# A change to a kernel

A Trainium2 kernel in Tile. Each change is traced through the code before it is run; then its result is given, and at the end why.

## The inputs

From the reference program:

~~~python
D_MODEL = 1024
BATCH = 1
SEQ = 256
DEPTH = 2
HEAD_DIM = 64
ROPE_DIM = HEAD_DIM // 4
ROPE_THETA = 500000.0
NORM_EPS = 1e-6
NEG_INF = -1e30
FORCE_SCORE = 1e6
MOBA_HEADS = D_MODEL // (2 * HEAD_DIM)
MOBA_BLOCK = 256
MOBA_TOPK = 3
MOBA_QCHUNK = 32
DIFF_HEADS = D_MODEL // (4 * HEAD_DIM)
DIFF_VDIM = 2 * HEAD_DIM
DIFF_QCHUNK = 128
MOBA_W = MOBA_HEADS * HEAD_DIM
DIFF_QK_W = DIFF_HEADS * 2 * HEAD_DIM
DIFF_V_W = DIFF_HEADS * DIFF_VDIM
EVEN_IN = 3 * MOBA_W + 2 * DIFF_QK_W + DIFF_V_W
EVEN_MIX = MOBA_W + DIFF_V_W
NSA_HEADS = D_MODEL // HEAD_DIM
NSA_GROUP = 4
NSA_KV_HEADS = NSA_HEADS // NSA_GROUP
CMP_BLOCK = 32
CMP_STRIDE = 16
CMP_HIDDEN = 256
SLC_BLOCK = 64
SLC_TOPN = 16
WINDOW = 512
NSA_QCHUNK = 16
NSA_Q_W = NSA_HEADS * HEAD_DIM
NSA_KV_W = NSA_KV_HEADS * HEAD_DIM
ODD_IN = NSA_Q_W + 6 * NSA_KV_W + 3 * NSA_HEADS
ODD_MIX = NSA_Q_W
MOE_GROUPS = 4
MOE_PER_GROUP = 4
MOE_EXPERTS = MOE_GROUPS * MOE_PER_GROUP
MOE_TOPK = 2
MOE_FF = 256
DEPTH_2 = 1
def setup_inputs(seed=0):
    out = dict(first_inputs(seed))
    for name, value in second_inputs(seed + 1).items():
        if name != "x":
            out[name + "_2"] = value
    return out
def setup_inputs(seed=0):
    import zlib
    import numpy as np
    out = dict(_drawn_inputs(seed))
    spreads = {}
    factors = {'norm1_g': 8.0,
     'norm2_g': 3.541,
     'ev_lambda': 8.0,
     'ev_subln_g': 6.379,
     'od_cmp_pos': 5.244,
     'od_cmp_b1': 8.0,
     'od_cmp_b2': 27.39,
     'moe_bg': 6.619,
     'moe_be': 8.0,
     'b_mod_2': 3.979,
     'conv_b_2': 5.006,
     'd_skip_2': 5.72,
     'ssd_norm_w_2': 6.205,
     'forget_b_2': 25.776,
     'b_router_group_2': 18.442,
     'b_router_expert_2': 56.318,
     'ln2_b_2': 2.822}
    for name, (base, spread) in spreads.items():
        noise = np.random.default_rng([zlib.crc32(name.encode()), seed]).standard_normal(out[name].shape)
        drawn = base * np.exp(spread * noise) if base else spread * noise
        out[name] = jnp.asarray(drawn.astype(out[name].dtype))
    for name, factor in factors.items():
        out[name] = (out[name] * factor).astype(out[name].dtype)
    return out
~~~

## The kernel

This version passes the check below. Parts that the changes do not touch are left out, as marked.

~~~python
import math
from contextlib import ExitStack, contextmanager
import concourse.bass as bass
import concourse.tile as tile
from concourse import mybir
from concourse.masks import make_identity
from concourse._compat import with_exitstack
F32 = mybir.dt.float32
F32R = mybir.dt.float32r
BF16 = mybir.dt.bfloat16
I32 = mybir.dt.int32
AF = mybir.ActivationFunctionType
OP = mybir.AluOpType
AX = mybir.AxisListType
ET = mybir.EngineType
P = 128
D = 1024
NT = 2
KB = D // P
HD = 64
NE = 16
CAP = 64
NEG = -1e30
NORM_EPS = 1e-6
LN_EPS = 1e-5
ALPHA = 2.0 ** 0.25
LAMBDA_INIT = 0.8 - 0.6
MORE_MAX = NT * P * 2 // (CAP + 1)
EXTRA_AT = 8
MIX_CAP = (10, 22, 34)
MOE_AT = (14, 27, 36)
LATER_AT = 12
GN = 4
ADA_PE = range(36)
NRING = 9
NLATE = 4
LATE_END = 4
GELU_C = math.sqrt(2.0 / math.pi)
@with_exitstack
def transformer_kernel(ctx: ExitStack, tc: tile.TileContext, A, out, stages=None):
    nc = tc.nc
    PE, ACT, DVE, POOL = nc.tensor, nc.scalar, nc.vector, nc.gpsimd
    def on(s):
        return stages is None or s in stages
    cp = ctx.enter_context(tc.tile_pool(name="cp", bufs=1))
    ring = ctx.enter_context(tc.tile_pool(name="ring", bufs=NRING))
    keep = ctx.enter_context(tc.tile_pool(name="keep", bufs=1))
    ps = ctx.enter_context(tc.tile_pool(name="ps", bufs=1, space=bass.MemoryType.PSUM))
    class Phase:
        pool = None
        def tile(self, *a, **k):
            return self.pool.tile(*a, **k)
    wk = Phase()
    @contextmanager
    def phase(name):
        with tc.tile_pool(name=name, bufs=1) as p:
            wk.pool = p
            yield
            wk.pool = None
    def f32(ap):
        return ap.bitcast(F32)
    def mm(o, l, r, start, stop):
        return PE.matmul(o, l, r, start=start, stop=stop, skip_group_check=True)
    def psA(name="pa"):
        return ps.tile([P, 512], F32, tag="pa", name=name, bufs=4)
    def psB(name="pb"):
        return ps.tile([P, 512], F32, tag="pb", name=name, bufs=4)
    def big(shape, dt=F32, name="big"):
        return keep.tile(shape, dt, tag="b8", name=name, bufs=5)
    def mid(shape, dt=F32, name="mid"):
        return wk.tile(shape, dt, tag="b4", name=name, bufs=NMID[0])
    def sml(shape, dt=F32, name="sml"):
        return keep.tile(shape, dt, tag="s", name=name, bufs=6)
    def row(name="row"):
        return keep.tile([P, 512], F32, tag="row", name=name, bufs=3)
    def tiny(shape, dt=F32, name="tiny"):
        return keep.tile(shape, dt, tag="tiny", name=name, bufs=20)
    NMID, NPR = [4], [3]
    late = [0]
    def rtile(name):
        if late[0]:
            late[0] += 1
            if (late[0] - 2) % (NRING + NLATE) >= NRING:
                return wk.tile([P, 2048], F32, tag="w2", name=name, bufs=NLATE)
        return ring.tile([P, 2048], F32, tag="w", name=name)
    def wtile(src, a, b, name="w"):
        step = 2048 // b
        out = []
        for a0 in range(0, a, step):
            n = min(step, a - a0)
            v = rtile(name)[:, :n * b].rearrange("p (a b) -> p a b", b=b)
            nc.sync.dma_start(v, src[:, a0:a0 + n])
            out += [v[:, j] for j in range(n)]
        return out
    ident = cp.tile([P, P], F32, name="ident")
    make_identity(nc, ident)
    identb = cp.tile([P, P], BF16, name="identb")
# ... lines 98 to 100 left out
    maskq = cp.tile([P, P], BF16, name="maskq")
    DVE.tensor_scalar(maskq, diff, 0.0, NEG, op0=OP.is_gt, op1=OP.mult)
    maskt = cp.tile([P, P], BF16, name="maskt")
    DVE.tensor_scalar(maskt, diff, 0.0, NEG, op0=OP.is_lt, op1=OP.mult)
    uinc = cp.tile([P, P], F32, name="uinc")
    DVE.tensor_scalar(uinc, diff, 0.0, None, op0=OP.is_ge)
    ustr = cp.tile([P, P], BF16, name="ustr")
    DVE.tensor_scalar(ustr, diff, 0.0, None, op0=OP.is_gt)
    ones = cp.tile([P, P], F32, name="ones")
    DVE.memset(ones, 1.0)
    mhalf = cp.tile([P, 1], F32, name="mhalf")
    DVE.memset(mhalf, -0.5)
    onesb = cp.tile([P, P], BF16, name="onesb")
    DVE.memset(onesb, 1.0)
    iota_c = cp.tile([P, CAP], F32, name="iota_c")
    POOL.iota(iota_c, pattern=[[1, CAP]], base=0, channel_multiplier=0, allow_small_or_imprecise_dtypes=True)
    iota_e = cp.tile([P, NE], F32, name="iota_e")
    POOL.iota(iota_e, pattern=[[1, NE]], base=0, channel_multiplier=0, allow_small_or_imprecise_dtypes=True)
    more = NT * P // CAP - 1
    iota_x = cp.tile([P, NE, more], F32, name="iota_x")
    POOL.iota(iota_x, pattern=[[-more, NE], [-1, more]], base=NE * more, channel_multiplier=0,
              allow_small_or_imprecise_dtypes=True)
    thr = cp.tile([P, NE, more], F32, name="thr")
    POOL.iota(thr, pattern=[[0, NE], [CAP, more]], base=CAP, channel_multiplier=0,
              allow_small_or_imprecise_dtypes=True)
    rank4 = cp.tile([P, 4], F32, name="rank4")
    POOL.iota(rank4, pattern=[[-1, 4]], base=4, channel_multiplier=0, allow_small_or_imprecise_dtypes=True)
    x = cp.tile([P, NT, D], F32, name="x")
    cT = {}
    def load_c(key, q):
        r = tiny([P, KB], name="craw" + key)
        q.dma_start(r, A[key].rearrange("o (p kb) -> p (o kb)", kb=KB))
        th = tiny([P, KB], name="cth" + key)
        ACT.activation(th, r, AF.Tanh, scale=0.5)
        DVE.scalar_tensor_tensor(th, th, 1.0, r, op0=OP.add, op1=OP.mult)
        t = cp.tile([P, KB, 32], F32, name="ct" + key)
        POOL.memset(t, 0.0)
        DVE.tensor_scalar(t[:, :, 0], th, 0.5, None, op0=OP.mult)
        cT[key] = t
    load_c("c", nc.sync)
    bcol = cp.tile([P, 3, 6, KB], F32, name="bcol")
    gcol = cp.tile([P, 2, 2, KB], F32, name="gcol")
    brow = cp.tile([48, P], F32, name="brow")
    def load_bias(l):
        b = A["ada_b"][l] if l < 2 else A["b_mod_2"][0]
        nc.scalar.dma_start(bcol[:, l], b.rearrange("(v p kb) -> p v kb", v=6, kb=KB))
        for a in range(2):
            nc.scalar.dma_start(brow[16 * l + 8 * a:16 * l + 8 * a + 8],
                                b[(3 * a + 2) * D:(3 * a + 3) * D].rearrange("(j d) -> j d", d=P))
    load_bias(0)
    for i in range(2):
        nc.scalar.dma_start(gcol[:, i], A[("norm1_g", "norm2_g")[i]].rearrange("l (p kb) -> p l kb", kb=KB))
    for t in range(NT):
        nc.scalar.dma_start(x[:, t], A["x"][0, t * P:(t + 1) * P])
    rope = cp.tile([P, NT, 2, 16], F32, name="rope")
    prm = cp.tile([P, P], F32, name="prm")
    convw = cp.tile([P, 80], F32, name="convw")
    wr = cp.tile([P, 3, KB, 20], F32, name="wr")
    br = cp.tile([P, 3, 20], F32, name="br")
    prm_r = sml([P, P], name="prm_r")
    DVE.memset(prm_r, 0.0)
    def load_rest():
        nc.scalar.dma_start(rope, A["rope"].rearrange("(t p) a b -> p t a b", p=P))
        load_c("c_2", nc.scalar)
        load_bias(1)
        load_bias(2)
        nc.scalar.dma_start(prm_r[0:64], A["conv_w_2"][0].rearrange("j (cb p) -> (j cb) p", p=P))
        nc.scalar.dma_start(prm_r[64:80], A["conv_b_2"][0].rearrange("(cb p) -> cb p", p=P))
        nc.scalar.dma_start(prm_r[80:88], A["ssd_norm_w_2"][0].rearrange("(cb p) -> cb p", p=P))
        nc.scalar.dma_start(prm_r[88:120], A["od_cmp_pos"][0].rearrange("k (j h) d -> (k j) (h d)", h=2))
        nc.scalar.dma_start(prm_r[120:121], A["ev_subln_g"])
        nc.scalar.dma_start(prm_r[121:122, 0:64], A["od_cmp_b2"][0, 0:1])
        nc.scalar.dma_start(prm_r[121:122, 64:128], A["od_cmp_b2"][0, 0:1])
        for l in range(3):
            for c0, c1, w, b in ((0, 4, "moe_wg", "moe_bg"), (4, 20, "moe_we", "moe_be")) if l < 2 else \
                    ((0, 4, "w_router_group_2", "b_router_group_2"), (4, 20, "w_router_expert_2", "b_router_expert_2")):
                i = l if l < 2 else 0
                nc.scalar.dma_start(wr[:, l, :, c0:c1], A[w][i].rearrange("(p kb) n -> p kb n", kb=KB))
                nc.scalar.dma_start(br[:, l, c0:c1], A[b][i].partition_broadcast(P))
        pp = psB("pprm")
        PE.transpose(pp[:, :P], prm_r, ident)
        DVE.tensor_copy(prm, pp[:, :P])
        DVE.tensor_scalar(convw, prm[:, 0:80], 0.5, None, op0=OP.mult)
    tasks = []
    def ada_w(l):
        return A["ada_w"][l] if l < 2 else A["w_mod_2"][0]
    def gemv(l, v, hf):
        c0 = v * D + hf * 512
        wt = wtile(ada_w(l)[:, c0:c0 + 512].rearrange("(p kb) n -> p kb n", kb=KB), KB, 512, name="wada")
        acc = row("acc")
        c = cT["c" if l < 2 else "c_2"]
        if done[0] in ADA_PE:
            p = psB("pgemv")
            for k in range(2):
                for j in range(4):
                    mm(p[32 * j:32 * j + 32], c[:, 2 * j + k], wt[2 * j + k], k == 0, k == 1)
            ACT.activation(acc, p, AF.Copy)
        else:
            DVE.tensor_scalar(acc, wt[0], c[:, 0, 0:1], None, op0=OP.mult)
            for kb in range(1, KB):
                DVE.scalar_tensor_tensor(acc, wt[kb], c[:, kb, 0:1], acc, op0=OP.mult, op1=OP.add)
        return acc
    def mod_cols(l, v, name, finish):
        t = cp.tile([P, KB], F32, name="mc" + name)
        def half(hf):
            acc = gemv(l, v, hf).rearrange("q (p kb) -> q kb p", kb=KB)
            p = psB("pmod")
            s = slice(64 * hf, 64 * hf + 64)
            for kb in range(KB):
                mm(p[s, kb:kb + 1], acc[:, kb], ones[:, 0:1], True, True)
            finish(t[s], p[s, :KB], s)
        for hf in range(2):
            tasks.append(lambda hf=hf: half(hf))
        return t
    def mod_shift(l, v, name):
        return mod_cols(l, v, name, lambda o, p, s: DVE.tensor_add(o, p, bcol[s, l, v]))
    def mod_scale(l, v, i, name):
        def finish(o, p, s):
            DVE.scalar_tensor_tensor(o, p, 1.0, bcol[s, l, v], op0=OP.add, op1=OP.add)
            if l < 2:
                DVE.tensor_mul(o, o, gcol[s, i, l])
        return mod_cols(l, v, name, finish)
    def mod_gate(l, v, name, plus):
        out_ = {}
        def half(hf):
            if hf == 0:
                out_["g"] = keep.tile([P, D], F32, tag="gate", name="gate" + name, bufs=2)
            acc = gemv(l, v, hf)
            p = psB("pgate")
            s = slice(hf * 512, (hf + 1) * 512)
            r = 16 * l + 8 * ((v - 2) // 3) + 4 * hf
            mm(p, ones, acc, True, False)
            for j in range(4):
                mm(p[:, j * P:(j + 1) * P], ident[0:48, r + j:r + j + 1].to_broadcast([48, P]), brow, False, j == 3)
            ACT.activation(out_["g"][:, s], p, AF.Copy, bias=plus)
        for hf in range(2):
# ... lines 237 to 240 left out
    def fill(n=1):
        while n > 0 and tasks and done[0] < cap[0]:
            tasks.pop(0)()
            done[0] += 1
            n -= 1
    def fill_to(n):
        cap[0] = max(cap[0], n)
        fill(n - done[0])
    def pow_rstd(o, i, scale, eps):
        DVE.tensor_scalar(o, i, scale, eps, op0=OP.mult, op1=OP.add)
        POOL.tensor_tensor(o, o, mhalf[:, 0:1].to_broadcast(o.shape) if len(o.shape) == 2 else mhalf[:, 0:1, None].to_broadcast(o.shape),
                           op=OP.pow)
    def rms_stats(src):
        ss = tiny([P, NT, 2], name="ss")
        for hf in range(2):
            for t in range(NT):
                ACT.activation(row("junk"), src[:, t, hf * 512:(hf + 1) * 512], AF.Square,
                               accum_out=ss[:, t, hf:hf + 1])
        r = tiny([P, NT], name="rstd")
        DVE.tensor_add(r, ss[:, :, 0], ss[:, :, 1])
        pow_rstd(r, r, 1.0 / D, NORM_EPS)
        return r, None
# ... lines 263 to 275 left out
    def stats(src, kind):
        return (rms_stats if kind == "rms" else ln_stats)(src)
# ... lines 278 to 292 left out
    def split_to(hi, lo, src, eng=None):
        ACT.activation(hi, src, AF.Copy)
        DVE.tensor_sub(lo, src, f32(hi))
    def transposed(xn, k2, ps_):
        p = ps_("ptr")
        for j in range(2):
            for t in range(NT):
                PE.transpose(p[:, j * 256 + t * P: j * 256 + (t + 1) * P], xn[:, t, 2 * k2 + j], ident)
        return p
# ... lines 302 to 320 left out
    def split_w(wv, n, name="ws"):
        hi = keep.tile([P, 512], F32R, tag="whi", name=name + "h", bufs=3)[:, :n]
        lo = keep.tile([P, 512], F32R, tag="wlo", name=name + "l", bufs=3)[:, :n]
        ACT.activation(hi, wv, AF.Copy)
        DVE.tensor_sub(lo, wv, f32(hi))
        return hi, lo
    def projA(h, src, n, kbs, k0=0):
        hi, lo = h
        wt = wtile(src[:, k0:], kbs - k0, n)
        if k0:
            wt = wtile(src[:, :k0], k0, n) + wt
        pt = [psA(f"pA{t}") for t in range(NT)]
        order = [(k0 + i) % kbs for i in range(kbs)]
        for kb in order:
            wh, wl = split_w(wt[kb], n)
            for t in range(NT):
                ts_ = slice(t * P, (t + 1) * P)
                mm(pt[t][:, :n], hi[:, kb, ts_], wh, kb == order[0], False)
                mm(pt[t][:, :n], hi[:, kb, ts_], wl, False, False)
                mm(pt[t][:, :n], lo[:, kb, ts_], wh, False, kb == order[-1])
        return pt
    def projB(h, src, n, small=False):
        hi, lo = h
        if small:
            wv = wk.tile([P, KB, 48], F32, tag="wsm", name="wsm", bufs=1)[:, :, :n]
            for c0, s in src:
                nc.sync.dma_start(wv[:, :, c0:c0 + s.shape[2]], s)
            wt = [wv[:, kb] for kb in range(KB)]
        else:
            wt = wtile(src, KB, n)
        nb = (n + P - 1) // P
        pt = [psA(f"pB{m}")[:, :256] for m in range(nb)]
        for kb in range(KB):
            wh, wl = split_w(wt[kb], n)
            for m in range(nb):
                c = slice(m * P, min(n, (m + 1) * P))
                mo = pt[m][0:c.stop - c.start]
                mm(mo, wh[:, c], hi[:, kb], kb == 0, False)
                mm(mo, wh[:, c], lo[:, kb], False, False)
                mm(mo, wl[:, c], hi[:, kb], False, kb == KB - 1)
        return [pt[m][0:min(P, n - m * P)] for m in range(nb)]
    def w_cols(w, c0, n):
        return w[:, c0:c0 + n].rearrange("(p kb) n -> p kb n", kb=KB)
    def w_nat(w, c0, n):
        return w[:, c0:c0 + n].rearrange("(kb p) n -> p kb n", p=P)
    def out_proj(oT, w, kbs, evac, k0=0):
        for hf in range(2):
            pt = projA(oT, w_nat(w, hf * 512, 512), 512, kbs, k0)
            for t in range(NT):
                evac(t, hf, pt[t])
    def resid(gate_, alpha):
        def f(t, hf, p):
            gate = gate_()
            s = slice(hf * 512, (hf + 1) * 512)
            tmp = row("rtmp")
            DVE.tensor_mul(tmp, p, gate[:, s])
            if alpha == 1.0:
                (POOL if t == 0 else DVE).tensor_add(x[:, t, s], x[:, t, s], tmp)
            else:
                DVE.scalar_tensor_tensor(x[:, t, s], x[:, t, s], alpha, tmp, op0=OP.mult, op1=OP.add)
        def all_(t, hf, p):
            if t is not None:
                return f(t, hf, p)
            for hf in range(2):
                for t in range(NT):
                    f(t, hf, p[t][hf])
        return all_
    def apply_rope(v, t, nh):
        T = v[:, :nh, 0:16]
        a = wk.tile([P, 16, 16], F32, tag="ropa", name="ropa", bufs=1)[:, :nh]
        b = wk.tile([P, 16, 16], F32, tag="ropb", name="ropb", bufs=1)[:, :nh]
        cos = rope[:, t, 0][:, None, :].to_broadcast([P, nh, 16])
        nsin = rope[:, t, 1, 0:8][:, None, :].to_broadcast([P, nh, 8])
        psin = rope[:, t, 1, 8:16][:, None, :].to_broadcast([P, nh, 8])
        POOL.tensor_mul(a, T, cos)
        POOL.tensor_mul(b[:, :, 0:8], T[:, :, 8:16], nsin)
        POOL.tensor_mul(b[:, :, 8:16], T[:, :, 0:8], psin)
        POOL.tensor_add(T, a, b)
    def evac_qk(pt, dst, nh, scale, rope_n):
        for t in range(NT):
            ACT.activation(dst[:, t], pt[t][:, :nh * HD].rearrange("p (h d) -> p h d", d=HD), AF.Copy, scale=scale)
            if rope_n:
                apply_rope(dst[:, t], t, rope_n)
    def evac_v(pt, dst, n):
        for t in range(NT):
            DVE.tensor_copy(dst[:, t], pt[t][:, :n])
    def pair_T(src, npair, name, dst=None):
        if dst is None:
            dst = mid([P, npair, NT * P], name=name)
        for i in range(0, npair, 2):
            p = psB("pqk")
            m = min(2, npair - i)
            for j in range(m):
                for t in range(NT):
                    PE.transpose(p[:, j * 256 + t * P: j * 256 + (t + 1) * P],
                                 src[:, t, 2 * (i + j):2 * (i + j) + 2].rearrange("p h d -> p (h d)"), ident)
            if (i // 2) % 2 == 0:
                ACT.activation(dst[:, i:i + m], p[:, :m * 256].rearrange("p (a b) -> p a b", b=256), AF.Copy)
            else:
                DVE.tensor_copy(dst[:, i:i + m], p[:, :m * 256].rearrange("p (a b) -> p a b", b=256))
        return dst
    def softmax_pair(qa, ka, normalise=True):
        pr = wk.tile([P, 2, 384], F32, tag="pr", name="pr", bufs=NPR[0])
# ... lines 424 to 439 left out
    def scale_p(pr, h, s0, s1):
        DVE.tensor_scalar(pr[:, h, 0:P], pr[:, h, 0:P], s0, None, op0=OP.mult)
        DVE.tensor_scalar(pr[:, h, P:384], pr[:, h, P:384], s1, None, op0=OP.mult)
    evn = [0]
    def prob_T(prh):
        p = psB("ppt")
        for j in range(3):
            PE.transpose(p[:, j * P:(j + 1) * P], prh[:, j * P:(j + 1) * P], ident)
        d = wk.tile([P, 384], F32, tag="prT", name="prT", bufs=4)
        evn[0] += 1
        if evn[0] % 2:
            ACT.activation(d, p[:, :384], AF.Copy)
        else:
            DVE.tensor_copy(d, p[:, :384])
        return d
    def pv(o, v, prT, start=True, stop=True):
        mm(o[:, 0:256], v(0), prT[:, 0:256], start, False)
        mm(o[:, P:256], v(1), prT[:, 256:384], False, stop)
    def pipelined(n, start, finish, ahead):
        got = {}
        for i in range(n + ahead):
            if i < n:
                got[i] = start(i)
            if i >= ahead:
                finish(i - ahead, got.pop(i - ahead))
    def attn_heads(npair, qa, ka, v, oh, ol, i0, after=None, ahead=1):
        def start(i):
            return softmax_pair([qa(2 * i), qa(2 * i + 1)], [ka(2 * i), ka(2 * i + 1)])
        def finish(i, got):
            pr, ri = got
            if after:
                after(i)
            po = psB("po")
            for h in range(2):
                scale_p(pr, h, ri[:, 0, h:h + 1], ri[:, 1, h:h + 1])
                prT = prob_T(pr[:, h])
                pv(po[h * HD:(h + 1) * HD], lambda t, hh=2 * i + h: v(t, hh), prT)
            split_to(oh[:, i0 + i], ol[:, i0 + i], po[:, :256])
        pipelined(npair, start, finish, ahead)
    def moe(l, kind, sc, sh, W, ff, gate, alpha, need, later=None):
        fb = ff // P
        wsc = wk.tile([P, KB, 20], F32, tag="wsc", name="wsc", bufs=1)
        DVE.tensor_mul(wsc, wr[:, l], sc[:, :, None].to_broadcast([P, KB, 20]))
        p = psB("pcst")
        for kb in range(KB):
            mm(p[:, 0:20], sh[:, kb:kb + 1].to_broadcast([P, P]), wr[:, l, kb], kb == 0, kb == KB - 1)
        if kind == "ln":
            for kb in range(KB):
                mm(p[:, 32:52], ones, wsc[:, kb], kb == 0, kb == KB - 1)
        cst = wk.tile([P, 2, 20], F32, tag="cst", name="cst", bufs=1)
        DVE.tensor_add(cst[:, 0], p[:, 0:20], br[:, l])
        if kind == "ln":
            DVE.tensor_copy(cst[:, 1], p[:, 32:52])
# ... lines 493 to 502 left out
        for kb in range(KB):
# ... lines 504 to 520 left out
        def first_of(v, m, oh):
            c = tiny([P, NT, 4], name="fo")
            DVE.tensor_tensor(c, v, m[:, :, None].to_broadcast([P, NT, 4]), op=OP.is_ge)
            DVE.tensor_mul(c, c, rank4[:, None, :].to_broadcast([P, NT, 4]))
            cm = tiny([P, NT], name="fom")
            DVE.tensor_reduce(cm, c, axis=AX.X, op=OP.max)
            DVE.tensor_tensor(oh, c, cm[:, :, None].to_broadcast([P, NT, 4]), op=OP.is_equal)
        gl = lg[:, :, 0:4]
        gm = tiny([P, NT], name="gm")
        DVE.tensor_reduce(gm, gl, axis=AX.X, op=OP.max)
# ... lines 531 to 538 left out
        DVE.tensor_reduce(m1, elg, axis=AX.X, op=OP.max)
# ... lines 540 to 542 left out
        DVE.scalar_tensor_tensor(el2, oh1, NEG, elg, op0=OP.mult, op1=OP.add)
        m2 = tiny([P, NT], name="m2")
        DVE.tensor_reduce(m2, el2, axis=AX.X, op=OP.max)
# ... lines 546 to 562 left out
        G = big([P, NT, NE * CAP], F32R, name="G")
        def slots(e0, n):
            for t in range(NT):
                DVE.tensor_tensor(G[:, t, e0 * CAP:(e0 + n) * CAP].rearrange("p (e c) -> p e c", c=CAP),
                                  iota_c[:, None, :].to_broadcast([P, n, CAP]),
                                  posm[:, t, e0:e0 + n, None].to_broadcast([P, n, CAP]), op=OP.is_equal)
        slots(0, GN)
        over = wk.tile([P, NE, more], F32, tag="over", name="over", bufs=1)
# ... lines 571 to 580 left out
        DVE.tensor_reduce(gw, ge, axis=AX.X, op=OP.add)
# ... lines 582 to 613 left out
        def slot_w(g, e, o, p):
            for t in range(NT):
                mm(p[0:CAP, o:o + 1], f32(g(t)), combf[:, t, e:e + 1], t == 0, t == NT - 1)
        def weights(e):
            def of(n, k):
                v = W[n][e]
                if len(v.shape) == 3:
                    v = v.rearrange("o a b -> (o a) b")
                return v.rearrange("(p k) n -> p k n", k=k)
            return [(of(n, k), k, c) for n, k, c in (("gate", KB, ff), ("up", KB, ff), ("down", fb, D))]
        def loaded(e):
            return [wtile(*a, "we") for a in weights(e)]
        def loaded_late(e):
            def one(src, k, c):
                n, have = 1024 // c, {}
                def get(i):
                    if i // n not in have:
                        v = wk.tile([P, 2048], F32, tag="w2", name="wx", bufs=NLATE)[:, :n * c]
                        v = v.rearrange("p (a b) -> p a b", b=c)
                        nc.scalar.dma_start(v, src[:, i // n * n:i // n * n + n])
                        have[i // n] = v
                    return have[i // n][:, i % n]
                return get
            return [one(*a) for a in weights(e)]
        def up_part(w, xg):
            ph = psB("ph")
            for kb in range(KB):
                mm(ph[0:64, :ff], xg(kb), w[0](kb), kb == 0, kb == KB - 1)
                mm(ph[64:128, :ff], xg(kb), w[1](kb), kb == 0, kb == KB - 1)
            return ph
        def act_part(ph, csi):
            gp, up = ph[0:64, :ff], ph[64:128, :ff]
            th = row("th")[0:CAP, :ff]
            ACT.activation(th, gp, AF.Tanh, scale=0.5)
            DVE.scalar_tensor_tensor(th, th, 1.0, gp, op0=OP.add, op1=OP.mult)
            a = wk.tile([CAP, 512], F32, tag="act", name="act", bufs=1)[:, :ff]
            DVE.scalar_tensor_tensor(a, th, csi, up, op0=OP.mult, op1=OP.mult)
            return a
        def slots_T(g):
            p = psB("pS")
            for t in range(NT):
                PE.transpose(p[0:CAP, t * P:(t + 1) * P], f32(g(t)), ident)
            S = wk.tile([P, NT * P], F32R, tag="S", name="S", bufs=3)
            ACT.activation(S[0:CAP], p[0:CAP, :256], AF.Copy)
            DVE.tensor_copy(S[CAP:P], f32(S[0:CAP]))
            return S
        def act_T(a):
            pT = psB("paT")
            av = a.rearrange("q (p f) -> q f p", f=fb)
            for f in range(fb):
                PE.transpose(pT[:, f * CAP:(f + 1) * CAP], av[:, f], ident[:CAP, :CAP])
            aT = wk.tile([P, 4 * CAP], F32, tag="aT", name="aT", bufs=2)[:, :fb * CAP]
            ACT.activation(aT, pT[:, :fb * CAP], AF.Copy)
            return aT
        def down_part(w, aT):
            py = psB("py")
            for f in range(fb):
                for hf in range(2):
                    mm(py[64 * hf:64 * hf + 64], aT[:, f * CAP:(f + 1) * CAP], w[2](f)[:, hf * 512:(hf + 1) * 512],
                       f == 0, f == fb - 1)
            y = [keep.tile([P, 512], F32R, tag=("whi", "wlo")[hf], name=f"y{hf}", bufs=3) for hf in range(2)]
            for hf in range(2):
                s, o = slice(64 * hf, 64 * hf + 64), slice(64 - 64 * hf, 128 - 64 * hf)
                ACT.activation(y[hf][s], py[s], AF.Copy)
                DVE.tensor_sub(y[hf][o], py[s], f32(y[hf][s]))
            return y
        def scatter(S, y, first, last):
            for t in range(NT):
                for hf in range(2):
                    mm(yacc[t][hf], S[:, t * P:(t + 1) * P], y[hf], first, last)
        def extra():
            top = tiny([P, 1], name="xtop")
            DVE.tensor_reduce(top, over.rearrange("p e b -> p (e b)"), axis=AX.X, op=OP.max)
            this = wk.tile([P, NE, more], F32, tag="xthis", name="xthis", bufs=1)
# ... lines 688 to 691 left out
            def pick(o, v):
                tmp = tiny([P, NE], name="xpick")
                DVE.tensor_mul(tmp, v, eoh)
                DVE.tensor_reduce(o, tmp, axis=AX.X, op=OP.add)
# ... lines 696 to 705 left out
            Gb = wk.tile([P, NT, CAP], F32R, tag="Gb", name="Gb", bufs=1)
# ... lines 707 to 723 left out
            for t in range(NT):
                mm(p[0:CAP, 0:1], f32(Gb[:, t]), cc[:, t:t + 1], t == 0, t == NT - 1)
            cb = tiny([CAP, 1], name="csb")
            DVE.tensor_scalar(cb, p[0:CAP, 0:1], 0.5, None, op0=OP.mult)
            S = slots_T(lambda t: Gb[:, t])
            a = act_part(up_part(w, lambda kb: xb[:, kb]), cb)
            scatter(S, down_part(w, act_T(a)), False, False)
        cs = tiny([CAP, NE], name="cs")
        def slot_ws(e0, n):
            p = psB("pcs")
            for e in range(e0, e0 + n):
                slot_w(lambda t: G[:, t, e * CAP:(e + 1) * CAP], e, e, p)
            DVE.tensor_scalar(cs[:, e0:e0 + n], p[0:CAP, e0:e0 + n], 0.5, None, op0=OP.mult)
# ... lines 737 to 742 left out
        for e in range(NE + 2):
# ... lines 744 to 753 left out
            if e < NE:
                S = slots_T(lambda t: G[:, t, e * CAP:(e + 1) * CAP])
# ... lines 756 to 767 left out
                late[0] = 0
            if e == LATER_AT and later:
                later()
            if e == EXTRA_AT:
                n = nc.values_load(nover_i[0:1, 0:1], engines=(ET.PE, ET.Activation, ET.DVE, ET.SP))
                for i in range(MORE_MAX):
                    with tc.If(n > i):
                        extra()
        fill_to(need)
        resid(gate, alpha)(None, None, yacc)
    def first_moe(l):
        moe(l, "rms", m[l]["sc2"], m[l]["sh2"],
            dict(gate=A["moe_w_gate"][l], up=A["moe_w_up"][l], down=A["moe_w_down"][l]), 256, m[l]["g2"], 1.0,
            12 * l + 12)
    def even_mixer(h, gate):
        w = A["ev_w_in"][0]
        lp = sml([P, 4, 64], name="lp")
        nc.sync.dma_start(lp, A["ev_lambda"].partition_broadcast(P).rearrange("p o a b -> p (o a) b"))
        lpr = sml([P, 2, 64], name="lpr")
        lpv = lp.rearrange("p (a b) d -> p a b d", b=2)
        DVE.tensor_mul(lpr, lpv[:, :, 0], lpv[:, :, 1])
        le = tiny([P, 2], name="le")
        DVE.tensor_reduce(le, lpr, axis=AX.X, op=OP.add)
        ACT.activation(le, le, AF.Exp)
        nlam = tiny([P, 1], name="nlam")
        DVE.tensor_sub(nlam, le[:, 1:2], le[:, 0:1])
        DVE.tensor_scalar(nlam, nlam, LAMBDA_INIT, None, op0=OP.subtract)
        def proj(c):
            return projA(h, w_cols(w, c * 512, 512), 512, KB)
        def hd(T):
            return lambda n: T[64 * (n % 2):64 * (n % 2) + 64, n // 2]
        oh = big([P, KB, NT * P], F32R, name="oTh")
        ol = big([P, KB, NT * P], F32R, name="oTl")
        qb = mid([P, NT, 8, HD], name="qb")
        pt = proj(3)
        load_rest()
        evac_qk(pt, qb, 8, 0.125, 8)
        fill()
        kb = mid([P, NT, 8, HD], name="kb")
        evac_qk(proj(4), kb, 8, 1.0, 8)
        fill()
        qT2 = pair_T(qb, 4, "qT2")
        kT2 = pair_T(kb, 4, "kT2")
        q2, k2 = hd(qT2), hd(kT2)
        vb = mid([P, NT, 512], name="vb")
        evac_v(proj(5), vb, 512)
        fill()
        ob = mid([P, NT, 4, P], name="ob")
        late = {}
        def between(i):
            if i == 0:
                late["qa"] = mid([P, NT, 8, HD], name="qa")
                evac_qk(proj(0), late["qa"], 8, 0.125, 8)
                fill()
            if i == 1:
                late["ka"] = mid([P, NT, 8, HD], name="ka")
                evac_qk(proj(1), late["ka"], 8, 1.0, 8)
                fill()
            if i == 2:
                late["qT"] = pair_T(late["qa"], 4, "qT")
                late["kT"] = pair_T(late["ka"], 4, "kT")
                late["va"] = mid([P, NT, 512], name="va")
                evac_v(proj(2), late["va"], 512)
                fill()
        def d_start(i):
            return softmax_pair([q2(2 * i), q2(2 * i + 1)], [k2(2 * i), k2(2 * i + 1)])
        def d_finish(i, got):
            pr, ri = got
            between(i)
            rl = tiny([P, 2], name="rl")
            DVE.tensor_scalar(rl, ri[:, :, 1], nlam, None, op0=OP.mult)
            scale_p(pr, 1, rl[:, 0:1], rl[:, 1:2])
            DVE.scalar_tensor_tensor(pr[:, 0, 0:P], pr[:, 0, 0:P], ri[:, 0, 0:1], pr[:, 1, 0:P],
                                     op0=OP.mult, op1=OP.add)
# ... lines 842 to 873 left out
    def odd_mixer(h, gate):
        w = A["od_w_in"][0]
        pg = projB(h, [(0, w_cols(w, 2560, 48))], 48, small=True)[0]
        gT = wk.tile([48, 256], F32, tag="gT", name="gT", bufs=1)
        ACT.activation(gT, pg, AF.Tanh, scale=0.5)
        gt = wk.tile([P, NT, 48], F32, tag="gtk", name="gtk", bufs=1)
# ... lines 880 to 883 left out
        gv = gt.rearrange("p t (h c) -> p t h c", c=3)
        def proj(c):
            return projA(h, w_cols(w, c * 512, 512), 512, KB)
        def dup_T(src, nh, evac):
            for i in range(0, nh, 2):
                p = psB("pdup")
                for j in range(2):
                    for t in range(NT):
                        PE.transpose(p[0:HD, j * 256 + t * P:j * 256 + (t + 1) * P], src[:, t, i + j], ident)
                evac(i, p[0:HD].rearrange("p (a b) -> p a b", b=256))
        kcv = mid([P, NT, 8, HD], name="kcv")
        evac_qk(proj(2), kcv, 8, 1.0, 4)
        fill()
        kc2 = big([P, 8, 256], name="kc2")
        def evac_c(i, p):
            ACT.activation(kc2[0:64, i:i + 2, 0:256], p, AF.Copy)
            DVE.tensor_copy(kc2[64:128, i:i + 2, 0:255], kc2[0:64, i:i + 2, 1:256])
# ... lines 901 to 915 left out
        for s in range(2):
            nc.sync.dma_start(b1[64 * s:64 * s + 64], A["od_cmp_b1"][0, s].partition_broadcast(64))
        hx = sml([P, 256], name="hx")
        hu = sml([P, 256], name="hu")
# ... lines 920 to 924 left out
        DVE.tensor_scalar(hu, hu, 0.044715, 1.0, op0=OP.mult, op1=OP.add)
        DVE.tensor_mul(hu, hu, hx)
        ACT.activation(hu, hu, AF.Tanh, scale=GELU_C)
        DVE.scalar_tensor_tensor(hu, hu, 1.0, hx, op0=OP.add, op1=OP.mult)
# ... lines 929 to 933 left out
        w2 = wk.tile([P, 2, 2, HD], F32, tag="cw2", name="cw2", bufs=1)
        nc.sync.dma_start(w2, A["od_cmp_w2"][0].rearrange("s (f p) e -> p s f e", p=P))
        w2d = wk.tile([P, 2, 2, HD], F32, tag="cw2d", name="cw2d", bufs=1)
        DVE.tensor_copy(w2d, w2[:, 0, :, None, :].to_broadcast([P, 2, 2, HD]))
# ... lines 938 to 940 left out
        kcT = wk.tile([P, 60], F32, tag="kcT", name="kcT", bufs=1)
        DVE.tensor_scalar(kcT, p[:, 0:60], prm[:, 121:122], None, op0=OP.add)
        b2v = wk.tile([16, HD], F32, tag="b2v", name="b2v", bufs=1)
        nc.sync.dma_start(b2v, A["od_cmp_b2"][0, 1].partition_broadcast(16))
        vc = wk.tile([P, 4, HD], F32, tag="vc", name="vc", bufs=1)
        for r in range(4):
# ... lines 947 to 952 left out
        b2b = wk.tile([P, HD], F32, tag="b2b", name="b2b", bufs=1)
        nc.sync.dma_start(b2b, A["od_cmp_b2"][0, 1].partition_broadcast(P))
        for r in range(4):
            s = slice(32 * r, 32 * r + 15)
            DVE.tensor_add(vc[s], vc[s], b2b[s, None, :].to_broadcast([15, 4, HD]))
        qT = big([P, 8, 256], name="qnT")
        for c in range(2):
            q = mid([P, NT, 8, HD], name="qn")
            evac_qk(proj(c), q, 8, 0.125, 8)
            fill()
            pair_T(q, 4, "qnT", qT[:, 4 * c:4 * c + 4])
        kwT = big([P, 4, 2, 256], name="kwT")
        vw = big([P, 2, NT, 256], name="vw")
        for s in range(2):
            kv = mid([P, NT, 8, HD], name="kvw")
            evac_qk(proj(3 + s), kv, 8, 1.0, 4)
            fill()
            def evac_k(i, p, s=s):
                ACT.activation(kwT[0:64, i:i + 2, s], p, AF.Copy)
                DVE.tensor_copy(kwT[64:128, i:i + 2, s], kwT[0:64, i:i + 2, s])
            dup_T(kv, 4, evac_k)
            POOL.tensor_copy(vw[:, s], kv[:, :, 4:8].rearrange("p t h d -> p t (h d)"))
        cmask = wk.tile([P, NT, 15], F32, tag="cmask", name="cmask", bufs=1)
        POOL.iota(cmask, pattern=[[P, NT], [-16, 15]], base=-31, channel_multiplier=1,
                  allow_small_or_imprecise_dtypes=True)
        cval = wk.tile([P, NT], F32, tag="cval", name="cval", bufs=1)
        DVE.tensor_scalar(cval, cmask[:, :, 0], 0.0, None, op0=OP.is_ge)
        DVE.tensor_scalar(cmask, cmask, 0.0, NEG, op0=OP.is_lt, op1=OP.mult)
        pcT = mid([P, 4, NT * P], name="pcT")
        for t in range(NT):
# ... lines 983 to 989 left out
            e = wk.tile([P, 16, 32], F32, tag="ec", name="ec", bufs=1)
# ... lines 991 to 1010 left out
        def o_start(n):
# ... lines 1012 to 1024 left out
            pr = wk.tile([P, 2, 384], F32, tag="pr", name="pr", bufs=NPR[0])
# ... lines 1026 to 1052 left out
    OFF = [0]
    for s in (1024, 2048, 16, 512, 512, 512, 8, 1024, 1024):
        OFF.append(OFF[-1] + s)
    def hybrid_mixer(h, emit):
        w = A["w_in_2"][0]
        pd = projB(h, [(0, w_cols(w, OFF[2], 16)), (16, w_cols(w, OFF[6], 8))], 24, small=True)[0]
        bcol = wk.tile([24, 2], F32, tag="bcol", name="bcol", bufs=1)
        nc.sync.dma_start(bcol[0:16, 0:1], A["dt_bias_2"].rearrange("o h -> h o"))
        nc.sync.dma_start(bcol[16:24, 0:1], A["forget_b_2"].rearrange("o h -> h o"))
        POOL.iota(bcol[:, 1:2], pattern=[[0, 1]], base=0, channel_multiplier=1, allow_small_or_imprecise_dtypes=True)
        DVE.tensor_scalar(bcol[:, 1:2], bcol[:, 1:2], 16.0, None, op0=OP.is_lt)
        DVE.tensor_scalar(bcol[:, 1:2], bcol[:, 1:2], 2.0, -1.0, op0=OP.mult, op1=OP.add)
        def t24(nm):
            return sml([24, 256], name=nm)
# ... lines 1067 to 1070 left out
        DVE.tensor_scalar(u, e, 1.0, None, op0=OP.add)
# ... lines 1072 to 1076 left out
        DVE.scalar_tensor_tensor(z, v, 0.0, z, op0=OP.max, op1=OP.add)
# ... lines 1078 to 1080 left out
        dtn = wk.tile([P, NT, 24], F32, tag="dtn", name="dtn", bufs=1)
        DVE.tensor_copy(dtn, p[:, :48].rearrange("p (t n) -> p t n", t=NT))
        alog = wk.tile([P, 16], F32, tag="alog", name="alog", bufs=1)
        nc.sync.dma_start(alog, A["a_log_2"][0].partition_broadcast(P))
        ACT.activation(alog, alog, AF.Exp)
        a = wk.tile([P, NT, 16], F32, tag="adt", name="adt", bufs=1)
# ... lines 1087 to 1095 left out
        cum = wk.tile([P, 64], F32, tag="cum", name="cum", bufs=1)
        DVE.tensor_copy(cum, p[:, 0:64])
        nF = cum[:, 0:16].rearrange("p (t h) -> p t h", t=NT)
        toend = wk.tile([P, 3, 16], F32, tag="toend", name="toend", bufs=1)
# ... lines 1100 to 1105 left out
        def conv_block(cb, pt, dst):
            ub = wk.tile([P, 260], F32, tag="ub", name="ub", bufs=1)
            POOL.memset(ub[:, 0:3], 0.0)
            ACT.activation(ub[:, 3:259], pt, AF.Copy)
            v = sml([P, 256], name="cv")
            DVE.tensor_scalar(v, ub[:, 0:256], convw[:, cb:cb + 1], convw[:, 64 + cb:65 + cb], op0=OP.mult, op1=OP.add)
            for j in range(1, 4):
                DVE.scalar_tensor_tensor(v, ub[:, j:j + 256], convw[:, 16 * j + cb:16 * j + cb + 1], v,
                                         op0=OP.mult, op1=OP.add)
            th = sml([P, 256], name="cth")
            ACT.activation(th, v, AF.Tanh)
            DVE.scalar_tensor_tensor(dst, th, 1.0, v, op0=OP.add, op1=OP.mult)
        def conv_chunk(c):
            pts = projB(h, w_cols(w, OFF[1] + c * 512, 512), 512)
            for m, pt in enumerate(pts):
                cb = 4 * c + m
                dst = xsT[:, cb] if c < 2 else (bT if c == 2 else cTt)[:, m]
                conv_block(cb, pt, dst)
            fill()
        qk = []
        for c in range(2):
            au = mid([P, NT, 8, 66], name=f"aug{c}")
            pt = projA(h, w_cols(w, OFF[3 + c], 512), 512, KB)
            for t in range(NT):
                ACT.activation(au[:, t, :, 0:64], pt[t].rearrange("p (h d) -> p h d", d=HD), AF.Copy,
                               scale=0.125 if c == 0 else 1.0)
            if c == 0:
# ... lines 1133 to 1138 left out
            T = big([66, 8, 256], name=f"augT{c}")
# ... lines 1140 to 1170 left out
        dsk_r = wk.tile([P, 16], F32, tag="dskr", name="dskr", bufs=1)
        nc.sync.dma_start(dsk_r, A["d_skip_2"][0].partition_broadcast(P))
        dsk = wk.tile([P, 8], F32, tag="dsk", name="dsk", bufs=1)
        for j in range(2):
            DVE.tensor_copy(dsk[64 * j:64 * j + 64], dsk_r[64 * j:64 * j + 64, j:16:2])
        nw = wk.tile([P, 8], F32, tag="nw", name="nw", bufs=1)
        DVE.tensor_copy(nw, prm[:, 80:88])
        for b in range(8):
            py = psA("py_ssd")
            for hh in range(2):
# ... lines 1181 to 1187 left out
                dm = wk.tile([P, 384], F32, tag="prT", name="dm", bufs=4)
# ... lines 1189 to 1198 left out
        g2s = wk.tile([P, 256], F32, tag="g2s", name="g2s", bufs=1)
        for c in range(2):
            pts = projB(h, w_cols(w, OFF[0] + c * 512, 512), 512)
            fill()
            for m, pt in enumerate(pts):
                b = 4 * c + m
                th = sml([P, 256], name="zth")
                ACT.activation(th, pt, AF.Tanh, scale=0.5)
                DVE.scalar_tensor_tensor(th, th, 1.0, pt, op0=OP.add, op1=OP.mult)
                g = sml([P, 256], name="gb")
                DVE.scalar_tensor_tensor(g, xsT[:, b], 0.5, th, op0=OP.mult, op1=OP.mult)
# ... lines 1210 to 1223 left out
        DVE.tensor_scalar(rss, rss, 0.5, None, op0=OP.mult)
        mg = big([P, NT, D], name="merged")
        def gated_proj(oT, wo, kbs, off, evac):
            for hf in range(2):
                s = slice(hf * 512, (hf + 1) * 512)
                gt = mid([P, NT, 512], name="sig")
                pt = projA(h, w_cols(w, off + hf * 512, 512), 512, KB)
                for t in range(NT):
                    ACT.activation(gt[:, t], pt[t], AF.Tanh, scale=0.5)
                    POOL.tensor_scalar(gt[:, t], gt[:, t], 1.0, None, op0=OP.add)
                pt = projA(oT, w_nat(wo, hf * 512, 512), 512, kbs)
                for t in range(NT):
                    evac(t, s, pt[t], gt[:, t])
        def ev_att(t, s, p, gt):
            DVE.scalar_tensor_tensor(mg[:, t, s], p, 0.5, gt, op0=OP.mult, op1=OP.mult)
        def ev_ssd(t, s, p, gt):
            tmp = row("stmp")
            DVE.scalar_tensor_tensor(tmp, p, rss[:, t:t + 1], gt, op0=OP.mult, op1=OP.mult)
            DVE.tensor_add(mg[:, t, s], mg[:, t, s], tmp)
# ... lines 1243 to 1255 left out
    def rows(tiles, *vs):
        for t, v in zip(tiles, vs):
            nc.sync.dma_start(t, v.partition_broadcast(P))
        return tiles
    def deep_norm(gt, bt, out_=None):
        r, nb = ln_stats(x)
        for t in range(NT):
            for hf in range(2):
# ... lines 1264 to 1271 left out
                if out_ is not None:
                    nc.sync.dma_start(out_[0, t * P:(t + 1) * P, s], x[:, t, s])
    def ada(l):
        plus = 0.0 if l < 2 else 1.0
        return dict(sh1=mod_shift(l, 0, f"sh1{l}"), sc1=mod_scale(l, 1, 0, f"sc1{l}"),
                    g1=mod_gate(l, 2, f"g1{l}", plus), sh2=mod_shift(l, 3, f"sh2{l}"),
                    sc2=mod_scale(l, 4, 1, f"sc2{l}"), g2=mod_gate(l, 5, f"g2{l}", plus))
    m = [ada(l) for l in range(3)]
    for l in range(2):
        if l == 0 and not on("mix0"):
            load_rest()
        if l or not on("mix0"):
            fill_to(12 * l + 4)
# ... lines 1285 to 1296 left out
    if on("fin"):
        fg = big([P, D], name="fg")
        nc.sync.dma_start(fg, A["final_g"].partition_broadcast(P))
        r, _ = rms_stats(x)
        for t in range(NT):
# ... lines 1302 to 1313 left out
            def later():
                t = big([P, 2, D], name="lnp")
                ln.extend(rows([t[:, 0], t[:, 1]], A["ln2_g_2"][0], A["ln2_b_2"][0]))
# ... lines 1317 to 1320 left out
    else:
        fill_to(36)
        for t in range(NT):
            nc.sync.dma_start(out[0, t * P:(t + 1) * P], x[:, t])
_INS = ['x', 'c', 'norm1_g', 'norm2_g', 'final_g', 'ada_w', 'ada_b', 'ev_w_in', 'ev_w_out', 'ev_lambda',
        'ev_subln_g', 'od_w_in', 'od_w_out', 'od_cmp_pos', 'od_cmp_w1', 'od_cmp_b1', 'od_cmp_w2', 'od_cmp_b2',
        'moe_wg', 'moe_bg', 'moe_we', 'moe_be', 'moe_w_gate', 'moe_w_up', 'moe_w_down', 'c_2', 'w_mod_2',
        'b_mod_2', 'w_in_2', 'conv_w_2', 'conv_b_2', 'dt_bias_2', 'a_log_2', 'd_skip_2', 'ssd_norm_w_2',
        'forget_b_2', 'w_ssd_o_2', 'w_att_o_2', 'w_o_2', 'ln1_g_2', 'ln1_b_2', 'w_router_group_2',
        'b_router_group_2', 'w_router_expert_2', 'b_router_expert_2', 'w_gate_2', 'w_up_2', 'w_down_2',
        'ln2_g_2', 'ln2_b_2']
def rope_table():
    import numpy as np
    pos = np.arange(256, dtype=np.float32)
    inv = (np.float32(500000.0) ** (-np.arange(0, 16, 2, dtype=np.float32) / np.float32(16))).astype(np.float32)
    ang = pos[:, None] * inv[None, :]
    c, s = np.cos(ang), np.sin(ang)
    t = np.stack([np.concatenate([c, c], 1), np.concatenate([-s, s], 1)], 1)
    return np.ascontiguousarray(t.astype(np.float32))
def build(inputs, stages=None):
# ... lines 1341 to 1343 left out
    arrays, A = {}, {}
    for name in _INS + ["rope"]:
        a = rope_table() if name == "rope" else np.ascontiguousarray(inputs[name])
        arrays[f"in_{name}_dram"] = a
        A[name] = nc.dram_tensor(f"in_{name}_dram", a.shape, mybir.dt.from_np(a.dtype), kind="ExternalInput").ap()
    out = nc.dram_tensor("out_0_dram", (1, 256, 1024), F32, kind="ExternalOutput").ap()
# ... lines 1350 to 1352 left out
def kernel(**inputs):
    from concourse.bass_utils import run_bass_kernel_spmd
    nc, arrays = build(inputs)
    r = run_bass_kernel_spmd(nc, [arrays], core_ids=[0])
    return r.results[0]["out_0_dram"]
~~~

## The check

Each version is built for the chip and then run in the instruction-level simulator with its race detector on. The run must end, and the outputs must be finite and agree with the reference within bounds. A version can fail by a data race, a semaphore race, a deadlock, NaN or inf, wrong values, a read of memory that it has not written, or a refusal by the build. The simulator fills memory that was never written with NaN and refuses most reads of bytes that still belong to an earlier tile. Tile gives a tile its slot at its first write; tiles of one tag take their slots in the order in which the code first writes them, while other ready work may be reordered; a deadlock over slots is found when the kernel is built.

## Change 1, to the kernel above

~~~diff
--- before.py
+++ after.py
@@ -153,6 +153,7 @@
     for t in range(NT):
         nc.scalar.dma_start(x[:, t], A["x"][0, t * P:(t + 1) * P])
     rope = cp.tile([P, NT, 2, 16], F32, name="rope")
+    nc.scalar.dma_start(rope, A["rope"].rearrange("(t p) a b -> p t a b", p=P))
     prm = cp.tile([P, P], F32, name="prm")
     convw = cp.tile([P, 80], F32, name="convw")
     wr = cp.tile([P, 3, KB, 20], F32, name="wr")
@@ -160,23 +161,22 @@
     prm_r = sml([P, P], name="prm_r")
     DVE.memset(prm_r, 0.0)
     def load_rest():
-        nc.scalar.dma_start(rope, A["rope"].rearrange("(t p) a b -> p t a b", p=P))
-        load_c("c_2", nc.scalar)
+        load_c("c_2", nc.sync)
         load_bias(1)
         load_bias(2)
-        nc.scalar.dma_start(prm_r[0:64], A["conv_w_2"][0].rearrange("j (cb p) -> (j cb) p", p=P))
-        nc.scalar.dma_start(prm_r[64:80], A["conv_b_2"][0].rearrange("(cb p) -> cb p", p=P))
-        nc.scalar.dma_start(prm_r[80:88], A["ssd_norm_w_2"][0].rearrange("(cb p) -> cb p", p=P))
-        nc.scalar.dma_start(prm_r[88:120], A["od_cmp_pos"][0].rearrange("k (j h) d -> (k j) (h d)", h=2))
-        nc.scalar.dma_start(prm_r[120:121], A["ev_subln_g"])
-        nc.scalar.dma_start(prm_r[121:122, 0:64], A["od_cmp_b2"][0, 0:1])
-        nc.scalar.dma_start(prm_r[121:122, 64:128], A["od_cmp_b2"][0, 0:1])
+        nc.sync.dma_start(prm_r[0:64], A["conv_w_2"][0].rearrange("j (cb p) -> (j cb) p", p=P))
+        nc.sync.dma_start(prm_r[64:80], A["conv_b_2"][0].rearrange("(cb p) -> cb p", p=P))
+        nc.sync.dma_start(prm_r[80:88], A["ssd_norm_w_2"][0].rearrange("(cb p) -> cb p", p=P))
+        nc.sync.dma_start(prm_r[88:120], A["od_cmp_pos"][0].rearrange("k (j h) d -> (k j) (h d)", h=2))
+        nc.sync.dma_start(prm_r[120:121], A["ev_subln_g"])
+        nc.sync.dma_start(prm_r[121:122, 0:64], A["od_cmp_b2"][0, 0:1])
+        nc.sync.dma_start(prm_r[121:122, 64:128], A["od_cmp_b2"][0, 0:1])
         for l in range(3):
             for c0, c1, w, b in ((0, 4, "moe_wg", "moe_bg"), (4, 20, "moe_we", "moe_be")) if l < 2 else \
                     ((0, 4, "w_router_group_2", "b_router_group_2"), (4, 20, "w_router_expert_2", "b_router_expert_2")):
                 i = l if l < 2 else 0
-                nc.scalar.dma_start(wr[:, l, :, c0:c1], A[w][i].rearrange("(p kb) n -> p kb n", kb=KB))
-                nc.scalar.dma_start(br[:, l, c0:c1], A[b][i].partition_broadcast(P))
+                nc.sync.dma_start(wr[:, l, :, c0:c1], A[w][i].rearrange("(p kb) n -> p kb n", kb=KB))
+                nc.sync.dma_start(br[:, l, c0:c1], A[b][i].partition_broadcast(P))
         pp = psB("pprm")
         PE.transpose(pp[:, :P], prm_r, ident)
         DVE.tensor_copy(prm, pp[:, :P])
@@ -799,12 +799,12 @@
         oh = big([P, KB, NT * P], F32R, name="oTh")
         ol = big([P, KB, NT * P], F32R, name="oTl")
         qb = mid([P, NT, 8, HD], name="qb")
-        pt = proj(3)
-        load_rest()
-        evac_qk(pt, qb, 8, 0.125, 8)
+        evac_qk(proj(3), qb, 8, 0.125, 8)
         fill()
         kb = mid([P, NT, 8, HD], name="kb")
-        evac_qk(proj(4), kb, 8, 1.0, 8)
+        pt = proj(4)
+        load_rest()
+        evac_qk(pt, kb, 8, 1.0, 8)
         fill()
         qT2 = pair_T(qb, 4, "qT2")
         kT2 = pair_T(kb, 4, "kT2")
~~~

### Trace

1. The hunks, in order.
   - Hunk 1: the `rope` DMA is issued on `nc.scalar` directly after `rope = cp.tile([P, NT, 2, 16], ...)`, outside `load_rest`.
   - Hunk 2, within `load_rest`: the `rope` load is gone. `load_c("c_2", ...)` goes to `nc.sync`. The seven `prm_r` DMAs and the twelve `wr`/`br` DMAs go to `nc.sync`. `load_bias(1)` and `load_bias(2)` keep `nc.scalar`. They write `bcol[:, 1]`, `bcol[:, 2]` and rows of `brow`.
   - Hunk 3, `even_mixer`: `load_rest()` moves from between `proj(3)` and its evacuation to between `proj(4)` and its evacuation. One `evac_qk` and one `fill()` now come ahead of it. PSUM tags "pa" (4 slots) and "pb" (4 slots) are involved, with pool tags "tiny" and "s".

2. The early `rope` load. Does the first reader find it written? `apply_rope` reads `rope[:, t, 0]` and `rope[:, t, 1, 0:8]` in `evac_qk(proj(3), qb, 8, 0.125, 8)`. The write `nc.scalar.dma_start(rope, ...)` stands in the setup code, ahead of `even_mixer` in program order. The source view "(t p) a b -> p t a b" is the old one: 256 rows give [128, 2, 2, 16], the tile's shape. The dependency from DMA to reader is generated from the tile access, so this hunk is sound.

3. The queue change to `nc.sync`. Is each operand legal there? All are plain fp32 copies from DRAM to SBUF. The Trainium skill's DMA page puts plain copies on SP or ACT alike, while casts and accumulates need GpSimd. No cast is present. The two halves `prm_r[121:122, 0:64]` and `[64:128]` are disjoint bytes, and rows 122 to 127 come from `DVE.memset(prm_r, 0.0)`. The memset is traced earlier and the DMAs must wait on it. Each destination's completion is tracked by a generated wait, so nothing rests on queue order.

4. Slots around the moved call. Could the SP queue block on something that needs the queue itself? `proj(4)` traces its weight loads first: `wtile` with b = 512 has step 4, so 8 row blocks take two ring tiles of nine. The new SP DMAs follow and write `cp` tiles, `craw` in tag "tiny" (20 slots) and `prm_r` in tag "s" (6 slots). `prm_r`, `lp` and `lpr` make three tiles of "s". For PSUM, `proj(4)` holds two "pa" tiles while `pp = psB("pprm")` takes one "pb" tile, and that tile is released after `DVE.tensor_copy(prm, ...)`. The transpose of `prm_r` sits on PE after `proj(4)`'s matmuls and waits for DMAs that need nothing from PE. No cycle appears.

5. Which reads now precede `load_rest`? The values it writes are `cT["c_2"]`, `bcol[:, 1:3]`, `brow[16:48]`, `prm`, `convw`, `wr` and `br`. `evac_qk(proj(3), ...)` reads none of these. The new `fill()` before it, however, runs a queued task, so the task order matters.

6. Task order. `ada(l)` evaluates `sh1`, `sc1`, `g1`, `sh2`, `sc2`, `g2`, each with two halves. For l = 0 the indices are 0 and 1 for sh1, 2 and 3 for sc1, 4 and 5 for g1, 6 and 7 for sh2, 8 and 9 for sc2, 10 and 11 for g2. This agrees with `12 * l + 12` as the need of a MoE layer and with `fill_to(12 * l + 4)` as what a mixer needs beforehand: shift and scale. The append lines of `mod_gate` are left out, but the visible `for hf in range(2):` and these counts fit two tasks each.

7. How many tasks are done when `proj(3)` has run? Its operand `h` is the normalised input with sc1 and sh1 applied, so tasks 0 to 3 are done. The lines that set the cap before `even_mixer` are left out. The printed `MIX_CAP = (10, 22, 34)` gives 10 for layer 0. The mixer has six printed `fill()` calls, after chunks 3, 4, 5, 0, 1 and 2, and 4 + 6 = 10. The next entries, 22 and 34, are 12 apart, as the tasks are. The first `fill()` therefore pops task 4, provided that cap is in force at that point; if the cap were still 4, all six calls would do nothing.

8. Task 4 by hand: `mod_gate(0, 2, "g10", 0.0)`, hf = 0. `gemv(0, 2, 0)` uses `cT["c"]`, loaded at the top, and is sound. Then r = 16*0 + 8*0 + 4*0 = 0, and for j = 0..3:
   `mm(p[:, j * P:(j + 1) * P], ident[0:48, r + j:r + j + 1].to_broadcast([48, P]), brow, False, j == 3)`.
   The moving operand is the whole of `brow`, all 48 partitions, whatever l is. The one-hot column of `ident` selects row j by multiplying the other 47 rows by zero.

9. Who has written those 48 rows? `brow = cp.tile([48, P], F32, name="brow")` has no memset after it. `load_bias(0)` writes rows `16 * l + 8 * a` for a = 0, 1: rows 0 to 7 and 8 to 15. Rows 16 to 31 come from `load_bias(1)` and rows 32 to 47 from `load_bias(2)`, and both are called only in `load_rest`. Before the change, `load_rest()` ran before `evac_qk(pt, qb, ...)` and so before the first `fill()`. After it, the first `fill()` traces the matmul with rows 16 to 47 not written.

10. Could the scheduler still place the later DMAs first? The matmul is traced before them, so the DMAs into `brow[16:48]` are writes after a read and are made to wait for it. The read cannot see the later data on any schedule. `brow` is in the `cp` pool, with bufs=1 and its own default tag, and that pool is opened first, so no earlier tile owned those bytes. They hold the simulator's NaN fill.

11. Does multiplication by zero hide it? A matmul sums all 48 contraction rows, and 0 × NaN is NaN. Every column of `p` then becomes NaN, `ACT.activation(out_["g"][:, s], p, AF.Copy, bias=plus)` copies it to the gate's first half, and `resid` multiplies the mixer's output by it and adds it to `x`. The fault would reach the output if the run went on.

12. Remaining readers. `cT["c_2"]` and `bcol[:, 2]` are read from task 24 on, `bcol[:, 1]` from task 12 on. `prm` row data serves the later part of `even_mixer` and later mixers, `wr` and `br` serve `moe`. All come after the second chunk, where `load_rest` now stands. Task 5, popped by the second `fill()`, follows `load_rest()` and would find `brow` complete. Only task 4 is hit.

13. Weighing. The queue moves and the `rope` move close cleanly. The one fault is that a full-tile read of `brow` by the first gate half comes before two thirds of the tile is written. It is fixed by program order, not timing. It depends on the unseen cap being above 4 at that point, which the counts of step 7 support strongly. The forecast is a failure first met as a read of never-written memory. If it is reported only through its effect, it appears as NaN in the gate's PSUM tile.

Verdict before the run: it reads memory that it has not written, or goes out of bounds (chance of passing: 5 in 100).

### Result

The version read memory that it had not written, or went out of bounds.

~~~text
RuntimeError: Attempt to read data for sbuf tensor brow_111 (id: 27) accessed memory that's partially uninitialized
~~~

## Trying a fix

Steps 8 and 9 found this fault. The message's brow_111 is `brow`: task 4's matmul reads its 48 rows, of which only 0 to 15 are written. A repair can write rows 16 to 47 beforehand; clearing the tile leaves the moved loads where they are.

~~~diff
--- before.py
+++ after.py
@@ -142,4 +142,5 @@
     gcol = cp.tile([P, 2, 2, KB], F32, name="gcol")
     brow = cp.tile([48, P], F32, name="brow")
+    DVE.memset(brow, 0.0)
     def load_bias(l):
         b = A["ada_b"][l] if l < 2 else A["b_mod_2"][0]
~~~

The memset makes all 48 rows finite before any bias load. Task 4 selects rows 0 to 3, so rows 16 to 47 add zero times zero. The later DMAs into them wait for that read and land before a task selects them. No tile or slot is added. The remaining risk is a slot order or another early reader in a left-out line that the first error hid. Chance of passing: 92 in 100.

The patched version passed the check.

The pass confirms that unwritten rows of `brow` were the fault and that the first error hid no second one that the check finds; the patched version was not run on a chip. The memset cures it and keeps every move of the change, but the `brow` DMAs of `load_bias(0)` now wait for it. Calling `load_bias(1)` and `load_bias(2)` beside `load_bias(0)` should also serve by the code (not run), at the price of loading those biases early. That task 4 was the reader rests on the left-out cap lines.

## Why change 1 failed

The deciding rule is the check's own: memory that was never written may as a rule not be read as an operand of a plain matmul, even where the product is a multiplication by zero. In the first passing kernel, `load_rest()` before the first `fill()` of `even_mixer` protected the read.

On a chip (not run), finite leftovers times zero would do no harm, while NaN or inf leftovers would spoil the gate. The code does not fix what SBUF holds there, so harm is unclear.

The trace in hindsight. The forecast of a failure was right, by the real cause. Steps 8 and 9 decided it, and they hold.

Steps 6 and 7 rested partly on left-out lines: the appends in `mod_gate`, and the cap in force at the first `fill()`. The result settles that some read of `brow` met unwritten rows, which makes a cap above 4 at that `fill()` likely but does not show that it was 10; the message names no instruction. Step 11's NaN path to the output was not run to the end, since the checker stopped at the read. The patched version's pass agrees with step 13, which found the queue moves and the `rope` move clean, though no run tested either alone.

To carry over. When a call that loads a shared tile is moved past a point that runs queued work, list the queued tasks that can now run earlier and check the full extent each reads, including rows that a one-hot operand multiplies by zero.
